# A change to a kernel

A Trainium2 kernel in raw Bass for eight cores. Each change is traced through the code before it is run; then its result is given, and at the end why.

## The inputs

From the reference program:

~~~python
D_MODEL = 1024
BATCH = 32
SEQ = 256
DEPTH = 1
DEC_BATCH = 8
DEC_SEQ = 4096
PAST_LEN = 512
GRID_W = 64
D_RNN = 1024
RNN_HEADS = 16
RNN_HEAD_DIM = D_RNN // RNN_HEADS
CONV_W = 4
CONV_LEFT = 2
LRU_C = 8.0
D_GMLP = 1024
GMLP_GROUPS = 8
GMLP_GROUP_DIM = D_GMLP // GMLP_GROUPS
CHUNK = 128
D_FF = 2816
N_MOD = 9
EPS = 1e-6
IN_COLS = 2 * D_RNN + 2 * D_GMLP + 2 * D_MODEL
IN_SPLITS = (D_RNN, 2 * D_RNN, 2 * D_RNN + D_GMLP, 2 * D_RNN + 2 * D_GMLP,
             2 * D_RNN + 2 * D_GMLP + D_MODEL)
kernel_name = "hybrid_rglru_gmlp_diffusion_step"
def setup_inputs(seed: int = 0) -> dict:
    key = jax.random.key(seed)
    ks = jax.random.split(key, 40)
    nrm = lambda k, shape, s: jax.random.normal(k, shape, jnp.float32) * s
    gain = lambda k, shape: 1.0 + 0.02 * jax.random.normal(k, shape, jnp.float32)
    L = DEPTH
    a0 = jax.random.uniform(ks[18], (L, 2, D_RNN), jnp.float32, 0.9, 0.999)
    return {
        "x_prompt": nrm(ks[0], (BATCH, SEQ, D_MODEL), 1.0),
        "x_sample": nrm(ks[1], (DEC_BATCH, DEC_SEQ, D_MODEL), 1.0),
        "state_rnn_fwd": nrm(ks[2], (DEC_BATCH, DEPTH, D_RNN), 1.0),
        "state_rnn_bwd": nrm(ks[3], (DEC_BATCH, DEPTH, D_RNN), 1.0),
        "c": nrm(ks[4], (DEC_BATCH, D_MODEL), 1.0),
        "c_ctx": nrm(ks[5], (D_MODEL,), 1.0),
        "w_mod": nrm(ks[6], (L, D_MODEL, N_MOD * D_MODEL), D_MODEL ** -0.5),
        "b_mod": nrm(ks[7], (L, N_MOD * D_MODEL), 0.02),
        "norm1": gain(ks[8], (L, D_MODEL)),
        "norm2": gain(ks[9], (L, D_MODEL)),
        "norm3": gain(ks[10], (L, D_MODEL)),
        "ff1_gate": nrm(ks[11], (L, D_MODEL, D_FF), D_MODEL ** -0.5),
        "ff1_up": nrm(ks[12], (L, D_MODEL, D_FF), D_MODEL ** -0.5),
        "ff1_down": nrm(ks[13], (L, D_FF, D_MODEL), D_FF ** -0.5),
        "w_in": nrm(ks[14], (L, D_MODEL, IN_COLS), D_MODEL ** -0.5),
        "conv_w": nrm(ks[15], (L, CONV_W, D_RNN), CONV_W ** -0.5),
        "conv_b": nrm(ks[16], (L, D_RNN), 0.02),
        "w_r": nrm(ks[17], (L, 2, RNN_HEADS, RNN_HEAD_DIM, RNN_HEAD_DIM), RNN_HEAD_DIM ** -0.5),
        "b_r": nrm(ks[19], (L, 2, D_RNN), 0.02),
        "w_i": nrm(ks[20], (L, 2, RNN_HEADS, RNN_HEAD_DIM, RNN_HEAD_DIM), RNN_HEAD_DIM ** -0.5),
        "b_i": nrm(ks[21], (L, 2, D_RNN), 0.02),
        "lam": jnp.log(a0 / (1.0 - a0)),
        "gmlp_norm": gain(ks[22], (L, D_GMLP)),
        "w_s": nrm(ks[23], (L, GMLP_GROUPS, CHUNK, CHUNK), CHUNK ** -0.5),
        "b_s": gain(ks[24], (L, GMLP_GROUPS, CHUNK)),
        "w_br": nrm(ks[25], (L, D_RNN, D_MODEL), D_RNN ** -0.5),
        "w_bg": nrm(ks[26], (L, D_GMLP, D_MODEL), D_GMLP ** -0.5),
        "w_out": nrm(ks[27], (L, D_MODEL, D_MODEL), D_MODEL ** -0.5),
        "ff2_gate": nrm(ks[28], (L, D_MODEL, D_FF), D_MODEL ** -0.5),
        "ff2_up": nrm(ks[29], (L, D_MODEL, D_FF), D_MODEL ** -0.5),
        "ff2_down": nrm(ks[30], (L, D_FF, D_MODEL), D_FF ** -0.5),
        "norm_f": gain(ks[31], (D_MODEL,)),
    }
~~~

## The kernel

This version passes the check below. Parts that the changes do not touch are left out, as marked.

~~~python
import contextlib
import math
import numpy as np
import concourse.bass as bass
import concourse.mybir as mybir
from concourse.bass_utils import run_bass_kernel_spmd
F32 = mybir.dt.float32
BF16 = mybir.dt.bfloat16
I32 = mybir.dt.int32
AF = mybir.ActivationFunctionType
ALU = mybir.AluOpType
D = 1024
DFF = 2816
NJ = DFF // 128
NT = 10
EPS = 1e-6
GR = 32
DMABW = 270000.0
SWITCH_BIAS = 6.0
PE_LAT = 0.15
R_C0, R_C1, R_BMOD, R_N1, R_N2, R_N3, R_NF = 0, 8, 16, 88, 96, 104, 112
R_CW, R_CB, R_BR, R_BI, R_LAM, R_SF, R_SB = 128, 160, 168, 184, 200, 216, 224
class Lazy:
    def __init__(self, vb, f):
        self.vb = vb
        self.f = f
    def get(self):
        return self.f(self.vb.b)
# ... lines 29 to 34 left out
def res(x):
    return x.get() if isinstance(x, Lazy) else x
class Prog:
    ENG = ("pe", "act", "dve", "pool", "sp")
# ... lines 39 to 46 left out
    def add(self, eng, emit, reads=(), writes=(), dma=False, dur=0.1, tbl=None, cost=0.0, vbs=()):
# ... lines 48 to 83 left out
        self.ops.append(dict(eng=eng, emit=emit, dma=dma, deps=deps, dur=dur, tbl=tbl, cost=cost, vbs=vbs, t=self.now, i=i,
                             grp=g, first=g is not None and self.first))
    def schedule(self, nbanks, lat, pe_lat, dma_lat, switch, bias):
# ... lines 87 to 108 left out
        def at(e, i):
# ... lines 110 to 127 left out
        while len(order) < n:
# ... lines 129 to 146 left out
            t0, e = best
# ... lines 148 to 166 left out
            dur = op["dur"]
# ... lines 168 to 183 left out
            if op["dma"]:
                st = max(end, dma_free)
# ... lines 186 to 210 left out
    def build(self, nc, stack, dma_ring):
# ... lines 212 to 227 left out
        for i, op in enumerate(ops):
# ... lines 229 to 231 left out
            for d in sorted(op["deps"], reverse=True):
# ... lines 233 to 243 left out
                waits.append(d)
# ... lines 245 to 302 left out
        def _(e):
            run("sp", e)
def build_nc():
    nc = bass.Bass("TRN2", target_bir_lowering=False)
    P = Prog()
    def din(name, shape):
        return nc.dram_tensor(name, list(shape), F32, kind="ExternalInput").ap()
    def dout(name, shape):
        return nc.dram_tensor(name, list(shape), F32, kind="ExternalOutput").ap()
    def dscr(name, shape, dt):
        return nc.dram_tensor(name, list(shape), dt, kind="Internal").ap()
# ... lines 314 to 322 left out
    PIECES = {"mod": (18, 4096), "gu1": (11, 4096), "wd1": (8, 2816), "wx": (2, 4096), "wg": (2, 4096),
              "wv": (2, 4096), "wu": (2, 4096), "f1": (4, 4096), "f2": (4, 4096), "wo": (2, 4096),
              "gu2": (11, 4096), "wd2": (8, 2816)}
    WSRC = {k: din("w_" + k, [n, 128, m]) for k, (n, m) in PIECES.items()}
    WSCR = {k: dscr("s_" + k, [n, 128, m], BF16) for k, (n, m) in PIECES.items() if k != "mod"}
    XA = dscr("XA", [NT, 128, 4096], F32)
# ... lines 329 to 334 stand in the diff
    with contextlib.ExitStack() as top:
        INFO = {}
        cur = [16640]
        def al(name, shape, dt, at=None):
            n = int(np.prod(shape[1:])) * (2 if dt == BF16 else 4)
            off = cur[0] if at is None else at
            if at is None:
                cur[0] += (n + GR - 1) // GR * GR
            h = nc.alloc_sbuf_tensor_at(name, list(shape), dt, offset=off)
            INFO[h[:].name] = (off, 2 if dt == BF16 else 4)
            return h
        PS = top.enter_context(nc.psum_tensor("PS", [128, 8, 512], F32))
        psname = PS[:].name
        def keys(ap):
            if isinstance(ap, Lazy):
                return [("vb", ap.vb.i)]
            st = ap.ap
            row = st[0][0]
            lo = hi = ap.offset % row
            for step, n in st[1:]:
                d = step * (n - 1)
                if d < 0:
                    lo += d
                else:
                    hi += d
            base, sz = INFO[ap.name]
            return range((base + lo * sz) // GR, (base + hi * sz + sz - 1) // GR + 1)
        def ks(*aps):
            out = []
            for a in aps:
                if a is not None and not isinstance(a, (int, float)):
                    out.extend(keys(a))
            return out
        def vbs(*aps):
# ... lines 369 to 379 left out
        def bank(v):
            return Lazy(v, lambda b: PS[:, b, :])
        def bankc(v, lo, hi):
            return Lazy(v, lambda b: PS[:, b, lo:hi])
        def mm(out, pairs, rd, start=True, stop=True, claim=(), before=None):
            def emit(e):
# ... lines 386 to 394 left out
        def act(out, in_, func, bias=None, scale=None, accum=None, claim=()):
            def emit(e):
                kw = {}
                if bias is not None:
                    kw["bias"] = bias
                if scale is not None:
                    kw["scale"] = scale
                if accum is not None:
                    kw["accum_out"] = accum
                return e.activation(out=out, in_=res(in_), func=func, **kw)
            P.add("act", emit, ks(in_, bias, scale), ks(out, accum, *claim), dur=0.17 + 0.00085 * cols(out) + (0.1 if bias is not None else 0.0),
                  tbl=TSET[func], vbs=vbs(in_))
        def tt(eng, out, in0, in1, op):
            P.add(eng, lambda e: e.tensor_tensor(out=out, in0=res(in0), in1=res(in1), op=op), ks(in0, in1), ks(out),
                  dur=0.15 + 0.00104 * cols(out), vbs=vbs(in0, in1))
        def ts(eng, out, in0, s1, s2, op0, op1=None):
            if op1 is None:
                P.add(eng, lambda e: e.tensor_scalar(out=out, in0=res(in0), scalar1=s1, scalar2=None, op0=op0), ks(in0, s1), ks(out),
                      dur=0.15 + 0.0008 * cols(out), vbs=vbs(in0))
            else:
                P.add(eng, lambda e: e.tensor_scalar(out=out, in0=res(in0), scalar1=s1, scalar2=s2, op0=op0, op1=op1),
                      ks(in0, s1, s2), ks(out), dur=0.15 + 0.0008 * cols(out), vbs=vbs(in0))
        def stt(out, in0, scalar, in1, op0, op1):
            P.add("dve", lambda e: e.scalar_tensor_tensor(out=out, in0=res(in0), scalar=scalar, in1=res(in1), op0=op0, op1=op1),
                  ks(in0, scalar, in1), ks(out), dur=0.18 + 0.0011 * cols(out), vbs=vbs(in0, in1))
        def cp(eng, out, in_):
            P.add(eng, lambda e: e.tensor_copy(out=out, in_=res(in_)), ks(in_), ks(out), dur=0.12 + 0.0005 * cols(out), vbs=vbs(in_))
        def memset(eng, ap, val):
            P.add(eng, lambda e: e.memset(ap, val), (), ks(ap), dur=0.1 + 0.0005 * cols(ap))
        ISSUE = {"sp": 0.08, "act": 0.08, "pool": 0.9}
        def dcost(ap, scale):
            sz = 2 if ap.dtype == BF16 else 4
            n = 1
            for _, m in ap.ap:
                n *= m
            return n * sz * scale / DMABW
        def ld(eng, out, in_, r=(), cast=False):
            P.add(eng, lambda e: e.dma_start(out=out, in_=in_), list(r), ks(out), dma=True, dur=ISSUE[eng],
                  cost=dcost(out, 2.6 if cast else 1.0))
        def st(eng, out, in_, w=()):
            P.add(eng, lambda e: e.dma_start(out=out, in_=in_), ks(in_), list(w), dma=True, dur=ISSUE[eng], cost=dcost(in_, 1.0))
        XG = [al("XG%d" % i, [128, 8, 512], F32) for i in range(2)]
        XM = al("XM", [128, 8, 512], BF16)
        HM = al("HM", [128, 8, 512], BF16)
        YG = al("YG", [128, 8, 512], BF16)
        ZB = al("ZB", [128, 8, 512], BF16)
        SQ = al("SQ", [128, 8, 512], BF16)
        NW = 4
        WR = [al("WR%d" % i, [128, 4096], BF16) for i in range(NW)]
        off = lambda t: INFO[t[:].name][0]
        hoff = [cur[0], cur[0] + NJ * 1024]
        H = [al("H%d" % i, [128, NJ, 512], BF16) for i in range(2)]
        M2 = [al("M2%d" % i, [128, 8, 512], F32, at=hoff[i]) for i in range(2)]
        VN = [al("VN%d" % i, [128, 4, D], BF16, at=hoff[i]) for i in range(2)]
        UT = [al("UT%d" % i, [128, 512], F32, at=hoff[0] + 8192 + 2048 * i) for i in range(4)]
        soff = cur[0]
        cur[0] = soff + 25344
        class Pool:
            def __init__(self, tag, spec):
                self.r = {}
                for nm, (n, cols, dt, at) in spec.items():
                    sz = cols * (2 if dt == BF16 else 4)
                    self.r[nm] = [al("%s%s%d" % (tag, nm, i), [128, cols], dt, at=at + sz * i) for i in range(n)]
                self.i = {nm: 0 for nm in spec}
            def get(self, nm):
                i = self.i[nm]
                self.i[nm] = i + 1
                return self.r[nm][i % len(self.r[nm])]
        o = hoff[1]
        PF = Pool("F", {"TH": (8, 520, F32, o), "TI": (8, 520, F32, o + 16640), "BB": (3, 520, F32, o + 33280),
                        "XC": (3, 520, F32, o + 39520), "XCB": (2, 528, BF16, o + 45760), "HF": (3, 512, F32, o + 39520)})
        assert o + 47872 <= cur[0]
# ... lines 467 to 479 stand in the diff
        NTMP = 4
        TMP = [al("TMP%d" % i, [128, 512], F32) for i in range(NTMP)]
        BD = al("BD", [128, 2, 2, 8, 128], BF16)
        GVB = al("GVB", [128, D], F32)
        WST = al("WST", [128, 8, 128], BF16)
        BSH = al("BSH", [2, 8, 128], BF16)
# ... lines 486 to 494 left out
        ONES = al("ONES", [128, 128], BF16)
# ... lines 496 to 510 left out
        def temp():
            t = TMP[tcnt[0] % NTMP]
            tcnt[0] += 1
            return t
# ... lines 515 to 523 left out
        def piece(kind, idx, first=False):
# ... lines 525 to 543 left out
        def mod_group(i, slots=None, stage=None):
            b = nb()
            for h in range(2):
# ... lines 547 to 560 left out
                def emit(e, w=w, h=h):
# ... lines 562 to 577 left out
        def norm_sq(xg, hh):
            act(SQ[:, 4 * hh:4 * hh + 4, :], xg[:, 4 * hh:4 * hh + 4, :], AF.Square)
        def norm_mm():
            b = nb()
            mm(bank(b), [(ONES[:], SQ[:, m, :]) for m in range(8)], [SQ[:], ONES[:]])
            return b
        rcnt = [0]
        def norm_rs(b, rs):
            rcnt[0] += 1
            P.grp, P.first = ("R", rcnt[0]), True
            act(rs[:], bank(b), AF.Ln, bias=EPSC[:, 0:1], scale=1.0 / D)
            P.first = False
            act(rs[:], rs[:], AF.Exp, scale=-0.5)
            P.grp = None
        def norm_apply(t, xg, k, rs, out, m, tm=None):
            c_ = cond(t)
            tm = temp() if tm is None else tm
            stt(tm[:], xg[:, m, :], NS[:, c_, k, m:m + 1], rs[:], ALU.mult, ALU.mult)
            act(out[:, m, :], tm[:], AF.Identity, bias=sh_ap(c_, k, m))
        def pos_add(t, xg, m):
            if t >= 8:
                return
            v = xg[:, m, :].rearrange("p (a b) -> p a b", b=64)
            if m < 4:
                tv = TAB[:, m, 8 * t:8 * t + 8].unsqueeze(2).broadcast_to([128, 8, 64])
            else:
                tv = TAB[:, m - 4, :].unsqueeze(1).broadcast_to([128, 8, 64])
            tt("dve", v, v, tv, ALU.add)
        def ff_gu(which, tiles, first):
            hold = {}
            def step(j):
# ... lines 609 to 612 left out
                for (xm, h) in tiles:
# ... lines 614 to 617 left out
                    for (b, a) in ((bg, 0), (bu, 1)):
                        mm(bank(b), [(wv[:, a, kc, jj * 128:(jj + 1) * 128], xm[:, kc, :]) for kc in range(8)], [w[:], xm[:]],
                           claim=(sg[:],) if a == 0 else (), before=bg if a == 1 else None)
# ... lines 621 to 623 left out
        def ff_d(which, tiles, first):
            def step(m):
                w = piece("wd%d" % which, m, first)
                for (t, xg, h) in tiles:
                    b = nb()
                    cut = NJ - 3 if m == 0 else NJ
                    mm(bank(b), [(w[:, j * 128:(j + 1) * 128], h[:, j, :]) for j in range(cut)],
                       [w[:, 0:2816], h[:, 0:cut, :]], stop=(cut == NJ))
                    if cut < NJ:
                        mm(bank(b), [(w[:, j * 128:(j + 1) * 128], h[:, j, :]) for j in range(cut, NJ)],
                           [w[:, 0:2816], h[:, cut:NJ, :]], start=False)
                    stt(xg[:, m, :], bank(b), GH[:, cond(t), 0 if which == 1 else 2, m:m + 1], xg[:, m, :], ALU.mult, ALU.add)
            return [(4.75 * len(tiles), lambda m=m: step(m)) for m in range(8)]
# ... lines 637 to 644 left out
        def wx_slice(pl, c, first):
            sl = pl.get("WX")
            i, q = c // 4, c % 4
            src = slice(q * 1024, (q + 1) * 1024)
            if first:
                ld("pool", sl[:], WSRC["wx"][i][:, src], cast=True)
                st("sp", WSCR["wx"][i][:, src], sl[:], [("W", "wx", i, q)])
            else:
                ld("sp", sl[:], WSCR["wx"][i][:, src], [("W", "wx", i, q)])
            return sl, 0
        def conv(pl, p, c, hm, w, o, jobs):
            b = nb()
            xc = pl.get("XC")
            xcb = pl.get("XCB")
            mm(bank(b), [(w[:, o + kc * 128:o + (kc + 1) * 128], hm[:, kc, :]) for kc in range(8)], [w[:, o:o + 1024], hm[:]],
               claim=(xc[:, 0:512],))
            W = width(p)
            tap = lambda k: vt(R_CW + 8 * k + c)
            if p < 8:
                act(xc[:, 0:512], bank(b), AF.Identity, bias=vt(R_CB + c), scale=tap(3))
                if p == 7:
                    ts("dve", xc[:, 512:513], bankc(b, 511, 512), tap(2), vt(R_CB + c), ALU.mult, ALU.add)
                for k in (2, 1, 0):
                    n0 = 3 - k
                    stt(xc[:, n0:512], bankc(b, 0, 512 - n0), tap(k), xc[:, n0:512], ALU.mult, ALU.add)
                    if p == 7 and k < 2:
                        stt(xc[:, 512:513], bankc(b, 510 + k - 1, 510 + k), tap(k), xc[:, 512:513], ALU.mult, ALU.add)
                    if p > 0:
                        stt(xc[:, 0:n0], XRC[:, c, k:3], tap(k), xc[:, 0:n0], ALU.mult, ALU.add)
                if p < 7:
                    cp("dve", XRC[:, c, 0:3], bankc(b, 509, 512))
            else:
                act(xc[:, 0:512], bank(b), AF.Identity, bias=vt(R_CB + c), scale=tap(2))
                x3 = xc[:, 0:512].rearrange("p (s l) -> p s l", l=256)
                for k, lo, hi in ((1, 1, 256), (0, 2, 256), (3, 0, 255)):
                    stt(x3[:, :, lo:hi], Lazy(b, lambda q, k=k, lo=lo, hi=hi: PS[:, q, :].rearrange("p (s l) -> p s l", l=256)[:, :, lo + k - 2:hi + k - 2]),
                        tap(k), x3[:, :, lo:hi], ALU.mult, ALU.add)
            act(xcb[:, 0:W], xc[:, 0:W], AF.Copy)
            jobs[(p, c)] = (xc, xcb)
        def gate(pl, p, c, d, xcv, jobs, s0=0, W=512):
            xc, xcb = xcv
            dc = 8 * d + c
            th = pl.get("TH")
            ti = pl.get("TI")
            spans = [(0, 512)] + ([(512, 513)] if W > 512 else [])
            for lo, hi in spans:
# ... lines 691 to 697 stand in the diff
            W = j["W"]
            stt(j["ti"][:, 0:W], j["ti"][:, 0:W], 1.0, j["xc"], ALU.add, ALU.mult)
        def ex1(pl, j, g):
            W, dc = j["W"], j["dc"]
            A = j["th"][:, 0:W]
            j["bb"] = pl.get("BB")
            P.grp, P.first = g, True
            act(A, A, AF.Exp, bias=L4[:, dc:dc + 1], scale=L4[:, dc:dc + 1], claim=(j["bb"][:, 0:W],))
            P.grp, P.first = None, False
            j["g"] = g
            stt(j["bb"][:, 0:W], A, 0.99999994, A, ALU.min, ALU.mult)
        def ex2(j):
            B = j["bb"][:, 0:j["W"]]
            P.grp = j["g"]
            act(B, B, AF.Ln, bias=ONEC[:, 0:1], scale=-1.0)
            P.grp = None
        def ex3(j):
            B = j["bb"][:, 0:j["W"]]
            P.grp = j["g"]
            act(B, B, AF.Exp, bias=LNH[:, 0:1], scale=0.5)
            P.grp = None
        def bx(j):
            W = j["W"]
            tt("dve", j["bb"][:, 0:W], j["bb"][:, 0:W], j["ti"][:, 0:W], ALU.mult)
        def scan(out, a, b, init):
            P.add("dve", lambda e: e.tensor_tensor_scan(out=out, data0=a, data1=b, initial=init, op0=ALU.mult, op1=ALU.add),
                  ks(a, b, init), ks(out), dur=0.2 + 0.0021 * cols(out))
        def scan_f(p, c, j):
            bb, A, W, h = j["bb"], j["th"], j["W"], j["ti"]
            if p < 8:
                s0 = 1 if p == 0 else 0
                init = vt(R_SF + c) if p == 0 else CAR[:, 0, c:c + 1]
                scan(h[:, s0:W], A[:, s0:W], bb[:, s0:W], init)
                if p < 7:
                    cp("dve", CAR[:, 0, c:c + 1], h[:, W - 1:W])
            else:
                for s_ in range(2):
                    q = slice(256 * s_, 256 * s_ + 256)
                    scan(h[:, q], A[:, q], bb[:, q], 0.0)
                cp("dve", STF[:, 2 * (p - 8):2 * (p - 8) + 2, c], h[:, 0:512].rearrange("p (s l) -> p s l", l=256)[:, :, 255])
        def scan_b(p, c, j):
            bb, A, h = j["bb"], j["th"], j["ti"]
            if p < 8:
                init = vt(R_SB + c) if p == 7 else CAR[:, 1, c:c + 1]
                scan(h[:, 0:512][:, ::-1], A[:, 0:512][:, ::-1], bb[:, 0:512][:, ::-1], init)
                if p > 0:
                    cp("dve", CAR[:, 1, c:c + 1], h[:, 0:1])
            else:
                for s_ in range(2):
                    q = slice(256 * s_, 256 * s_ + 256)
                    scan(h[:, q][:, ::-1], A[:, q][:, ::-1], bb[:, q][:, ::-1], 0.0)
                cp("dve", STB[:, 2 * (p - 8):2 * (p - 8) + 2, c], h[:, 0:512].rearrange("p (s l) -> p s l", l=256)[:, :, 0])
        def yr(c, jb, hf, g):
            bb = jb["ti"][:, 0:512]
            tt("dve", bb, bb, hf, ALU.add)
            tt("dve", g[:, c, :], g[:, c, :], bb, ALU.mult)
        clock = [0.0]
        def weave(main, sides):
            sides = sorted(sides, key=lambda x: x[0])
            k = 0
            t = 0.0
            t0 = clock[0]
            for dur, f in main:
                while k < len(sides) and sides[k][0] <= t:
                    P.now = t0 + sides[k][0]
                    sides[k][1]()
                    k += 1
                P.now = t0 + t
                f()
                t += dur
            while k < len(sides):
                P.now = t0 + sides[k][0]
                sides[k][1]()
                k += 1
            clock[0] = t0 + t
            P.now = clock[0]
        tk8 = lambda t: t[:].rearrange("p a b -> p (a b)")
        def ld_x(t, xg, r=()):
            ld("sp", tk8(xg), xin[t], r)
        def st_xa(eng, t, xg):
            st(eng, XA[t], tk8(xg), [("XA", t)])
# ... lines 779 to 782 left out
        def ld_hm(t):
            ld("sp", tk8(HM), HMS[t], [("HM", t)])
        def norm_sides(t, k, xg, rs, out, tq0, tq1, tm, ta, da, own=True):
            r = [] if tq0 is None else [(tq0, lambda: norm_sq(xg, 0))]
            r += [(tq1, lambda: norm_sq(xg, 1)), (tm, lambda: norm_rs(norm_mm(), rs))]
            for m in range(8):
                r.append((ta + da * m, lambda m=m: norm_apply(t, xg, k, rs, out, m, SQT[m % 4] if own else None)))
            return r
        def final_sides(t, xg, rs, tq0, tq1, tm, ta, da):
            def yf(m):
                stt(xg[:, m, :], xg[:, m, :], VT[:, R_NF + m:R_NF + m + 1], rs[:], ALU.mult, ALU.mult)
            r = [(tq0, lambda: norm_sq(xg, 0)), (tq1, lambda: norm_sq(xg, 1)), (tm, lambda: norm_rs(norm_mm(), rs))]
            for m in range(8):
                r.append((ta + da * m, lambda m=m: yf(m)))
            for q in range(4 if t == 0 else 1):
                n = 2 if t == 0 else 8
                r.append((ta + da * (q * n + n - 0.5), lambda q=q, n=n: st("sp" if t == 0 else "pool", yout[t][:, q * n * 512:(q + 1) * n * 512],
                                                                           xg[:, q * n:(q + 1) * n, :].rearrange("p a b -> p (a b)"), [("Y", t, q)])))
            return r
        def TC(t, i, hm, yg, gg, xg):
            return dict(t=t, vn=VN[i], m2=M2[i], hm=hm, yg=yg, gg=gg, xg=xg)
        def gr_steps(Ts, first):
            held = {}
            def step(T, c):
                if c not in held:
                    held[c] = held[c + 1] = held[c + 2] = held[c + 3] = piece("wg", c // 4, first)
                w = held[c]
                o = (c % 4) * 1024
                b = nb()
# ... lines 812 to 818 stand in the diff
                if "w" not in held:
                    held["w"] = [piece("wv", 0, first), piece("wv", 1, first)]
                hm, vn = T["hm"], T["vn"]
                gvs = []
                r = 4 * (T["t"] % 2) + n
                for h in range(2):
                    w = held["w"][h]
                    b = nb()
                    gv = temp()
                    mm(bank(b), [(hm[:, kc, n * 128:(n + 1) * 128], w[:, kc * 512:(kc + 1) * 512]) for kc in range(8)],
                       [hm[:], w[:]], claim=(gv[:],))
                    act(gv[:], bank(b), AF.Gelu_apprx_tanh)
                    act(vn[:, n, h * 512:(h + 1) * 512], gv[:], AF.Square, accum=SSV[:, 2 * r + h:2 * r + h + 1])
                    gvs.append(gv)
                tt("dve", RSV[:, r:r + 1], SSV[:, 2 * r:2 * r + 1], SSV[:, 2 * r + 1:2 * r + 2], ALU.add)
                ts("dve", RSV[:, r:r + 1], RSV[:, r:r + 1], 1.0 / D, EPS, ALU.mult, ALU.add)
                tt("pool", RSV[:, r:r + 1], RSV[:, r:r + 1], NEGH[:, 0:1], ALU.pow)
                for h in range(2):
                    stt(vn[:, n, h * 512:(h + 1) * 512], gvs[h][:], RSV[:, r:r + 1], GVB[:, h * 512:(h + 1) * 512], ALU.mult, ALU.mult)
            return [(3.5, lambda T=T, n=n: step(T, n)) for n in range(4) for T in Ts]
        def u_steps(Ts, first):
            held = {}
            gu = {}
            lag = 3 if len(Ts) == 1 else 1
            def um(T, g):
                if g % 4 == 0 and (g, "w") not in held:
                    held["w"] = piece("wu", g // 4, first)
                    held[(g, "w")] = 1
                w = held["w"]
                o = (g % 4) * 1024
# ... lines 849 to 854 stand in the diff
                b = nb()
                vn = T["vn"]
                def emit(e):
                    e.matmul(PS[:, b.b, :].rearrange("p (a b) -> p a b", b=128), lhsT=ONES[0:2, :],
                             rhs=BSH[0:2, g, :].unsqueeze(1).broadcast_to([2, 4, 128]), start=True, stop=False)
                    ins = None
                    for n in range(4):
# ... lines 862 to 868 stand in the diff
                    for T in Ts:
                        um(T, g)
                if 0 <= g - lag < 8:
                    for T in Ts:
                        mix(T, g - lag)
            return [(2.4 * len(Ts), lambda g=g: step(g)) for g in range(8 + lag)]
        def f_steps(loop, Ts, first):
            held = {}
            kind = "f1" if loop == 1 else "f2"
            def step(T, f):
                if f % 2 == 0 and f not in held:
                    held[f] = held[f + 1] = piece(kind, f // 2, first)
                w = held[f]
                hm, m2 = T["hm"], T["m2"]
# ... lines 883 to 885 left out
                ta = temp()
                mm(bank(bg), [(w[:, o + kc * 128:o + (kc + 1) * 128], hm[:, kc, :]) for kc in range(8)], [w[:], hm[:]], claim=(ta[:],))
                o += 1024
                src = T["yg"] if loop == 1 else T["gg"]
                mm(bank(bo), [(w[:, o + kc * 128:o + (kc + 1) * 128], src[:, kc, :]) for kc in range(8)], [w[:], src[:]], before=bg)
                act(ta[:], bank(bg), AF.Tanh, scale=0.5)
                if loop == 1:
                    stt(m2[:, f, :], ta[:], 1.0, bank(bo), ALU.add, ALU.mult)
# ... lines 894 to 898 left out
        def out_steps(Ts, first):
            held = {}
            def step(T, m):
                if m % 4 == 0 and m not in held:
                    held[m] = held[m + 1] = held[m + 2] = held[m + 3] = piece("wo", m // 4, first)
                w = held[m]
                xg = T["xg"]
                o = (m % 4) * 1024
                b = nb()
                mg = T["yg"]
                mm(bank(b), [(w[:, o + kc * 128:o + (kc + 1) * 128], mg[:, kc, :]) for kc in range(8)], [w[:], mg[:]])
                stt(xg[:, m, :], bank(b), GH[:, cond(T["t"]), 1, m:m + 1], xg[:, m, :], ALU.mult, ALU.add)
# ... lines 911 to 930 left out
        for nm, at in (("0", off(BD)), ("1", off(GVB)), ("2", soff + 16384), ("3", off(HM))):
            STQ.append(al("STQ" + nm, [128, 2048], F32, at=at))
        P.now = 6.0
# ... lines 934 to 966 left out
        for m in range(8):
            norm_apply(8, XG[0], 0, RS[0], XM, m)
        P.now = 6.0
        for m in range(8):
            norm_apply(9, XG[1], 0, RS[1], YG, m, SQT[m % 4])
        def bsh():
            ld("sp", GVB[0:1, :], bs_d[:, :])
            hi = BSH[0:1, :, :].rearrange("o g p -> o (g p)")
            cp("dve", hi, GVB[0:1, :])
            lo = TMP[0]
            lob = al("BSLO", [1, D], BF16, at=INFO[lo[:].name][0])
            tt("dve", lob[:], GVB[0:1, :], hi, ALU.subtract)
            st("sp", BSHS[0:1, :], hi, ["BSHS0"])
            st("sp", BSHS[1:2, :], lob[:], ["BSHS1"])
        def consts():
            ld("sp", BSH[:].rearrange("o g p -> o (g p)"), BSHS[:, :], ["BSHS0", "BSHS1"])
            ld("sp", GVB[:], gvb_d[:, :])
            ld("pool", WST[:].rearrange("p g q -> p (g q)"), wst_d[:, :])
            for d in range(2):
                ld("pool", BD[:, d].rearrange("p a c n -> p (a c n)"), bd_d[d])
        T8 = TC(8, 0, HM, YG, ZB, XG[1])
        T9 = TC(9, 1, XM, SQ, G9, XG[0])
        sides = [(60, lambda: ld_x(0, XGT, ks(H[1][:, 7, :]))),
                 (45, lambda: mod_group(2)), (100, lambda: mod_group(3)), (140, lambda: mod_group(4))]
# ... lines 991 to 1028 stand in the diff
        def c_e1(k):
            for j in jobs(k):
                ex1(PC, j, ("C", k))
        def c_e2(k):
            for j in jobs(k):
# ... lines 1034 to 1067 stand in the diff
        ld_xa(8, XG[1])
        main = f_steps(2, Ts, True) + out_steps(Ts, True)
# ... lines 1070 to 1095 stand in the diff
                        slot = held["w"] = WR[wcnt[0] % NW]
                        wcnt[0] += 1
                        ld("sp", slot[:], WSCR["wx"][c // 4], wx_keys(c // 4))
                    conv(PF, p, c, HM, held["w"], (c % 4) * 1024, J)
                    a, n, s0 = win(p)
                    st("pool", XCS[c][:, a:a + n], J[(p, c)][0][:, s0:s0 + n], [("XC", c, p)])
                def fscan(p, c):
                    j = J[(p, c, 0)]
                    bx(j)
                    scan_f(p, c, j)
                    a, n, s0 = win(p)
                    st("pool", HFS[c][:, a:a + n], j["ti"][:, s0:s0 + n], [("HF", c, p)])
                def fe1(p, c):
                    j = J[(p, c, 0)]
                    ex1(PF, j, (p, GF(p, c), 0 if (p, c, 1) not in J else 1))
                    ex2(j)
                    ex3(j)
                for c in range(8):
                    t0 = 19 + 5.6 * c
                    sides += [(t0, lambda p=p, c=c, held=held: fconv(p, c, held)),
                              (t0 + 7.9, lambda p=p, c=c: gate(PF, p, c, 0, J[(p, c)], J)),
                              (t0 + 12.9, lambda p=p, c=c: ix(J[(p, c, 0)])),
                              (77 + 4.5 * c, lambda p=p, c=c: fe1(p, c)), (82.5 + 4.5 * c, lambda p=p, c=c: fscan(p, c))]
            if A == 3:
                sides.append((40, lambda: mod_group(8)))
# ... lines 1121 to 1129 left out
        Ts = {t: TC(t, 0, HM, YG, ZB, XG[(7 - t) % 2]) for t in range(8)}
# ... lines 1131 to 1134 left out
        sides = norm_sides(7, 1, XG[1], RS[1], HM, None, 0.1, 7, 8, 1.4)
# ... lines 1136 to 1161 left out
        for c in range(8):
            t0 = 36 + 22 * c
# ... lines 1164 to 1173 left out
        HFB = {}
        def b_ldxc(p, c):
            xc = PF.get("XC")
            xcb = PF.get("XCB")
# ... lines 1178 to 1182 left out
        def b_ldhf(p, c):
            hf = HFB[c] = PF.get("HF")
# ... lines 1185 to 1188 left out
        def b_gate(p, c):
            xc, xcb = J[(p, c)]
# ... lines 1191 to 1202 left out
        for A in range(7, -1, -1):
            xg = Ts[A]["xg"]
            main = ff_gu(2, [(XM, H[0])], False) + ff_d(2, [(A, xg, H[0])], False)
            sides = final_sides(A, xg, RS[0], 100, 114, 118, 121, 2.4)
            if A >= 1:
                B = A - 1
                T = Ts[B]
                main += f_steps(1, [T], False) + f_steps(2, [T], False) + out_steps([T], False)
                for c in range(8):
                    t0 = 6 + 8.3 * c
# ... lines 1213 to 1226 left out
def make_in_maps(inputs):
# ... lines 1228 to 1244 left out
    def gu(wg, wu):
# ... lines 1246 to 1269 left out
    for kind, nm in enumerate(("w_r", "w_i")):
# ... lines 1271 to 1317 left out
~~~

## The check

Each version is built for the chip and then run in the instruction-level simulator with its race detector on. The run must end, and the outputs must be finite and agree with the reference within bounds. A version can fail by a data race, a semaphore race, a deadlock, NaN or inf, wrong values, a read of memory that it has not written, or a refusal by the build. The simulator fills memory that was never written with NaN and refuses most reads of bytes that still belong to an earlier tile.

## Change 1, to the kernel above

~~~diff
--- before.py
+++ after.py
@@ -329,6 +329,8 @@
     HMS = dscr("HMS", [NT, 128, 4096], BF16)
     XCS = dscr("XCS", [8, 128, 5120], F32)
     HFS = dscr("HFS", [8, 128, 5120], F32)
+    XC2 = dscr("XC2", [2, 8, 128, 512], F32)
+    HF2 = dscr("HF2", [2, 8, 128, 512], F32)
     XB = dscr("XB", [2, 128, 4096], F32)
     XM3 = dscr("XM3", [3, 128, 4096], BF16)
     BSHS = dscr("BSHS", [2, D], BF16)
@@ -467,13 +469,13 @@
         sq = off(SQ)
         PD = Pool("D", {"TH": (4, 520, F32, soff), "TI": (4, 520, F32, soff + 8320), "BB": (3, 520, F32, soff + 16640),
                         "XC": (2, 520, F32, sq), "XCB": (2, 528, BF16, sq + 4160), "WX": (1, 1024, BF16, soff + 22912)})
-        x0, x1 = off(XG[0]), off(XG[1])
+        x0 = off(XG[0])
+        P0 = Pool("Z", {"TH": (6, 520, F32, o), "TI": (6, 520, F32, o + 12480), "BB": (3, 520, F32, o + 24960),
+                        "XC": (3, 520, F32, o + 31200), "XCB": (2, 528, BF16, o + 37440), "WX": (4, 1024, BF16, o + 39552)})
+        assert o + 47744 <= cur[0]
         PC = Pool("C", {"TH": (4, 520, F32, soff), "TI": (4, 520, F32, soff + 8320), "BB": (4, 520, F32, soff + 16640),
-                        "XC": (3, 520, F32, x0 + 8192), "XCB": (1, 528, BF16, x0 + 14432), "WX": (3, 1024, BF16, hoff[1] + 16384)})
-        PC.r["XC"].append(al("CXC3", [128, 520], F32, at=hoff[0] + 16384))
-        PC.r["WX"].append(al("CWX3", [128, 1024], BF16, at=hoff[0] + 18464))
-        PC.r["XCB"].append(al("CXCB1", [128, 528], BF16, at=hoff[0] + 20512))
-        PC.r["XCB"] += [al("CXCB%d" % (2 + i), [128, 528], BF16, at=x1 + 1056 * i) for i in range(2)]
+                        "XC": (3, 512, F32, hoff[0] + 16384), "HF": (8, 512, F32, off(XG[1])), "XCB": (4, 512, BF16, x0 + 8192)})
+        PC.r["XC"] += [al("CXC%d" % (3 + i), [128, 512], F32, at=(hoff[1] + 16384, x0 + 12288)[i // 3] + 2048 * (i % 3)) for i in range(5)]
         G9 = al("G9", [128, 8, 512], BF16, at=x0)
         XGT = al("XGT", [128, 8, 512], F32, at=soff)
         RS = [al("RS%d" % i, [128, 512], F32) for i in range(2)]
@@ -691,7 +693,7 @@
                 for kind, dst, hb in ((0, th, HBR), (1, ti, HBI)):
                     b = nb()
                     mm(bankc(b, 0, hi - lo), [(BD[:, d, kind, c, :], xcb[:, s0 + lo:s0 + hi])],
-                       [BD[:, d, kind, c, :], xcb[:, s0 + lo:s0 + hi]])
+                       [BD[:, d, kind, c, :], xcb[:, s0 + lo:s0 + hi]], claim=(dst[:, lo:hi],))
                     act(dst[:, lo:hi], bankc(b, 0, hi - lo), AF.Tanh, bias=hb[:, dc:dc + 1], scale=0.5)
             jobs[(p, c, d)] = dict(th=th, ti=ti, W=W, xc=xc[:, s0:s0 + W], dc=dc)
         def ix(j):
@@ -812,7 +814,7 @@
                 hm = T["hm"]
                 mm(bank(b), [(w[:, o + kc * 128:o + (kc + 1) * 128], hm[:, kc, :]) for kc in range(8)], [w[:], hm[:]])
                 act(T["gg"][:, c, :], bank(b), AF.Gelu_apprx_tanh)
-            return [(1.75, lambda T=T, c=c: step(T, c)) for T in Ts for c in range(8)]
+            return [(1.75, lambda T=T, c=c: step(T, c)) for c in range(8) for T in Ts]
         def v_steps(Ts, first):
             held = {}
             def step(T, n):
@@ -849,6 +851,7 @@
                 b = nb()
                 hm = T["hm"]
                 t = gu[(T["t"], g)] = UT[(g * len(Ts) + Ts.index(T)) % 4]
+                gu[(T["t"], g, "b")] = b
                 mm(bank(b), [(w[:, o + kc * 128:o + (kc + 1) * 128], hm[:, kc, :]) for kc in range(8)], [w[:], hm[:]], claim=(t[:],))
                 act(t[:], bank(b), AF.Gelu_apprx_tanh)
             def mix(T, g):
@@ -862,7 +865,7 @@
                         ins = e.matmul(PS[:, b.b, n * 128:(n + 1) * 128], lhsT=vn[:, n, g * 128:(g + 1) * 128],
                                        rhs=WST[:, g, :], start=False, stop=(n == 3))
                     return ins
-                P.add("pe", emit, ks(ONES[:], BSH[:], WST[:], vn[:]), ks(bank(b)), dur=0.5, vbs=(b,))
+                P.add("pe", emit, ks(ONES[:], BSH[:], WST[:], vn[:]) + [("vo", gu[(T["t"], g, "b")].i)], ks(bank(b)), dur=0.5, vbs=(b,))
                 tt("dve", T["yg"][:, g, :], gu[(T["t"], g)][:], bank(b), ALU.mult)
             def step(g):
                 if g < 8:
@@ -991,38 +994,86 @@
         for m in range(8):
             sides.append((90 + 2 * m, lambda m=m: pos_add(0, XGT, m)))
         sides += norm_sides(0, 0, XGT, RS[0], ZB, 108, 112, 118, 122, 3)
-        sides.append((150, lambda: st("sp", XM3[2], tk8(ZB), [("XM3", 2)])))
         sides += [(205, lambda: norm_sq(XG[0], 0))]
         weave(ff_gu(1, [(XM, H[0]), (YG, H[1])], True) + ff_d(1, [(8, XG[0], H[0]), (9, XG[1], H[1])], True), sides)
         STQ.clear()
         bsh()
         consts()
-        norm_sq(XG[0], 1)
-        norm_rs(norm_mm(), RS[0])
+        J = {}
+        WXH = {}
+        TT = (8, 9)
+        HMX = {8: HM, 9: XM}
+        def n2(t, xg, hm):
+            rs = RS[t - 8]
+            if t == 9:
+                norm_sq(xg, 0)
+            norm_sq(xg, 1)
+            norm_rs(norm_mm(), rs)
+            for m in range(8):
+                norm_apply(t, xg, 1, rs, hm, m)
+            st_xa("sp", t, xg)
+        def z_front(c):
+            WXH[c] = wx_slice(P0, c, True)
+            for t in TT:
+                w, o = WXH[c]
+                conv(P0, t, c, HMX[t], w, o, J)
+                st("pool", XC2[t - 8, c], J[(t, c)][0][:, 0:512], [("XC2", t, c)])
+        def z_gates(c):
+            for t in TT:
+                gate(P0, t, c, 0, J[(t, c)], J)
+        def z_ix(c):
+            for t in TT:
+                ix(J[(t, c, 0)])
+        def z_e(c):
+            js = [J[(t, c, 0)] for t in TT]
+            for j in js:
+                ex1(P0, j, ("Z", c))
+            for j in js:
+                ex2(j)
+            for j in js:
+                ex3(j)
+        def z_scan(c):
+            for t in TT:
+                j = J[(t, c, 0)]
+                bx(j)
+                scan_f(t, c, j)
+                st("pool", HF2[t - 8, c], j["ti"][:, 0:512], [("HF2", t, c)])
+        def n1_sides(t, xg, tl, out=XM):
+            r = [(tl, lambda: ld_x(t, xg))]
+            for m in range(8):
+                r.append((50 + 1.4 * m, lambda m=m: pos_add(t, xg, m)))
+            r += norm_sides(t, 0, xg, RS[0], out, 62, 66, 70, 77, 2.2)
+            return r
+        sides = [(0.2, lambda: n2(8, XG[0], HM)), (6, lambda: n2(9, XG[1], XM)), (26, lambda: ld_x(0, XG[1]))]
         for m in range(8):
-            norm_apply(8, XG[0], 1, RS[0], HM, m)
-        st_xa("sp", 8, XG[0])
-        J = {}
-        def GF(p, c):
-            return c // 2
-        WXH = {}
-        def c_front(k):
-            T = (T8, T9)[k % 2]
-            for c in (2 * (k // 2), 2 * (k // 2) + 1):
-                if k % 2 == 0:
-                    WXH[c] = wx_slice(PC, c, True)
-                w, o = WXH[c]
-                conv(PC, T["t"], c, T["hm"], w, o, J)
+            sides.append((44 + 2 * m, lambda m=m: pos_add(0, XG[1], m)))
+        for c in range(8):
+            t0 = 17 + 11 * c
+            sides += [(t0, lambda c=c: z_front(c)), (t0 + 8, lambda c=c: z_gates(c)), (t0 + 13, lambda c=c: z_ix(c)),
+                      (t0 + 15, lambda c=c: z_e(c)), (t0 + 19, lambda c=c: z_scan(c))]
+        sides += n1_sides(1, XG[0], 24, YG)
+        sides += [(96, lambda: st("sp", XM3[2], tk8(YG), [("XM3", 2)]))]
+        sides += [(45, lambda: mod_group(5)), (85, lambda: mod_group(6))]
+        sides.append((101, lambda: norm_sq(XG[1], 0)))
+        weave(ff_gu(1, [(ZB, H[0])], False) + ff_d(1, [(0, XG[1], H[0])], False), sides)
         def kk(k):
             return 8 + k % 2, (2 * (k // 2), 2 * (k // 2) + 1)
+        def c_front(k):
+            t, cs = kk(k)
+            for c in cs:
+                xc = PC.get("XC")
+                xcb = PC.get("XCB")
+                ld("pool", xc[:], XC2[t - 8, c], [("XC2", t, c)])
+                J[(t, c)] = (xc, xcb)
         def c_gates(k):
             t, cs = kk(k)
-            for d in range(2):
-                for c in cs:
-                    gate(PC, t, c, d, J[(t, c)], J)
+            for c in cs:
+                xc, xcb = J[(t, c)]
+                act(xcb[:], xc[:], AF.Copy)
+                gate(PC, t, c, 1, J[(t, c)], J)
         def jobs(k):
             t, cs = kk(k)
-            return [J[(t, c, d)] for d in range(2) for c in cs]
+            return [J[(t, c, 1)] for c in cs]
         def c_ix(k):
             for j in jobs(k):
                 ix(j)
@@ -1034,34 +1085,28 @@
                 ex2(j)
             for j in jobs(k):
                 ex3(j)
+        CHF = {}
+        def c_hf(k):
+            t, cs = kk(k)
+            for c in cs:
+                hf = CHF[(t, c)] = PC.get("HF")
+                ld("pool", hf[:], HF2[t - 8, c], [("HF2", t, c)])
         def c_scan(k):
             t, cs = kk(k)
             for j in jobs(k):
                 bx(j)
             for c in cs:
-                scan_f(t, c, J[(t, c, 0)])
+                scan_b(t, c, J[(t, c, 1)])
             for c in cs:
-                scan_b(t, c, J[(t, c, 1)])
-        def c_yr(k):
-            t, cs = kk(k)
-            for c in cs:
-                yr(c, J[(t, c, 1)], J[(t, c, 0)]["ti"][:, 0:512], (T8, T9)[k % 2]["gg"])
-        def n9():
-            norm_sq(XG[1], 0)
-            norm_sq(XG[1], 1)
-            norm_rs(norm_mm(), RS[1])
-            for m in range(8):
-                norm_apply(9, XG[1], 1, RS[1], XM, m)
-            st_xa("sp", 9, XG[1])
-        sides = [(2, n9), (1, lambda: c_front(0)), (9, lambda: c_gates(0)), (13, lambda: c_ix(0))]
-        for c in range(8):
-            t0 = 17 + 22 * c
-            sides += [(t0, lambda c=c: c_e1(c)), (t0 + 3.5, lambda c=c: c_e2(c)), (t0 + 9, lambda c=c: c_scan(c)),
-                      (t0 + 12, lambda c=c: c_yr(c))]
-            if c < 7:
-                sides += [(t0 + 3, lambda c=c: c_front(c + 1)), (t0 + 13, lambda c=c: c_gates(c + 1)),
-                          (t0 + 18, lambda c=c: c_ix(c + 1))]
-        sides += [(100, lambda: mod_group(5)), (150, lambda: mod_group(6)), (180, lambda: mod_group(7))]
+                yr(c, J[(t, c, 1)], CHF[(t, c)][:], (T8, T9)[k % 2]["gg"])
+        sides = [(0.5, lambda: st_xa("pool", 0, XG[1]))]
+        sides += norm_sides(0, 1, XG[1], RS[0], YG, None, 0.1, 5, 6, 1.4, False)
+        sides += [(18, lambda: st("pool", HMS[0], tk8(YG), [("HM", 0)]))]
+        for k in range(8):
+            t0 = 4 + 17 * k
+            sides += [(t0 - 36, lambda k=k: c_front(k)), (t0, lambda k=k: c_gates(k)), (t0 + 4, lambda k=k: c_ix(k)),
+                      (t0 + 6, lambda k=k: c_e1(k)), (t0 + 9, lambda k=k: c_e2(k)), (t0 - 20, lambda k=k: c_hf(k)), (t0 + 14, lambda k=k: c_scan(k))]
+        sides += [(40, lambda: mod_group(7))]
         Ts = [T8, T9]
         main = gr_steps(Ts, True) + v_steps(Ts, True) + u_steps(Ts, True) + f_steps(1, Ts, True)
         weave(main, sides)
@@ -1070,26 +1115,23 @@
         sides = [(56.5, lambda: ld_xa(9, XG[0])), (56.6, lambda: ld("sp", tk8(XM), XM3[2], [("XM3", 2)]))]
         sides += [(72, lambda: st("pool", XB[0], tk8(XG[1]), [("XB", 0)]))]
         weave(main, sides)
-        def n1_sides(t, xg, tl):
-            r = [(tl, lambda: ld_x(t, xg))]
-            for m in range(8):
-                r.append((50 + 1.4 * m, lambda m=m: pos_add(t, xg, m)))
-            r += norm_sides(t, 0, xg, RS[0], XM, 62, 66, 70, 77, 2.2)
-            return r
-        for A in range(8):
+        def GF(p, c):
+            return c // 2
+        for A in range(1, 8):
             xg = XG[A % 2]
             xo = XG[1 - A % 2]
             p = A - 1
             main = ff_gu(1, [(XM, H[0])], False) + ff_d(1, [(A, xg, H[0])], False)
-            if A == 0:
-                sides = norm_sides(8, 2, XG[1], RS[0], HM, 0.1, 0.2, 4, 6, 1.2, False) + norm_sides(9, 2, XG[0], RS[1], ZB, 4.1, 4.2, 8, 16, 1.2)
-                sides += [(17, lambda: st("pool", XM3[0], tk8(HM), [("XM3", 0)])), (26, lambda: st("pool", XM3[1], tk8(ZB), [("XM3", 1)])), (0.1, lambda: st("pool", XB[1], tk8(XG[0]), [("XB", 1)])),
-                          (28, lambda: ld_x(0, XG[0]))]
+            if A == 1:
+                sides = norm_sides(8, 2, XG[1], RS[0], YG, 0.1, 0.2, 4, 6, 1.2, False) + norm_sides(9, 2, XG[0], RS[1], ZB, 4.1, 4.2, 8, 16, 1.2)
+                sides += [(17, lambda: st("pool", XM3[0], tk8(YG), [("XM3", 0)])), (26, lambda: st("pool", XM3[1], tk8(ZB), [("XM3", 1)])), (0.1, lambda: st("pool", XB[1], tk8(XG[0]), [("XB", 1)])),
+                          (0.05, lambda: ld_hm(0)), (28, lambda: ld_x(1, XG[1]))]
                 for m in range(8):
-                    sides.append((40 + 1.2 * m, lambda m=m: pos_add(0, XG[0], m)))
+                    sides.append((40 + 1.2 * m, lambda m=m: pos_add(1, XG[1], m)))
             else:
                 sides = norm_sides(p, 1, xo, RS[1], HM, None, 0.1, 5, 6, 1.4)
                 sides += [(0.2, lambda p=p, xo=xo: st_xa("pool", p, xo)), (18, lambda p=p: st_hm(p, HM))]
+            if A >= 1:
                 held = {}
                 def fconv(p, c, held):
                     if c % 4 == 0:
~~~

### Trace

1. The diff, in order.
 - DRAM scratch `XC2` and `HF2` is added, [2, 8, 128, 512] F32.
 - Pool `P0` is laid at `o = hoff[1]`. `PC` is re-laid: `XC` with 3 + 5 slots, `HF` with 8 slots at `off(XG[1])`, `XCB` with 4 at `x0 + 8192`.
 - `gate` gains `claim=(dst[:, lo:hi],)`.
 - `gr_steps` alternates tiles inside each c.
 - `um` records bank b, and `mix` reads a `("vo", ...)` key.
 - The context forward scan moves into a new weave with tile 0's FF1 (`n2`, `z_*`, `n1_sides`). The store of `XM3[2]` now comes from `YG`.
 - The next weave has `c_front`, `c_gates`, `c_hf` and `c_scan` for the backward direction, plus `norm_sides(0, 1, XG[1], ...)`.
 - The FF1 loop starts at A = 1, loads `HM` from `HMS[0]`, and x tile 1 into `XG[1]`.

2. Space in `P0`. TH takes 6 × 2080 = 12480 and TI the same, ending at 24960. BB adds 6240 (31200), XC 6240 (37440), XCB 2112 (39552), and WX 4 × 2048 (47744). The limit is 22528 + 25344 = 47872, so the assert holds with 128 bytes over.

3. Space in `PC`. The first three XC slots run from hoff[0]+16384 to +22528, above UT (8192 to 16384). XC 3 to 5 run from hoff[1]+16384 to +22528, above M2[1]. XC 6 and 7 lie at x0+12288 to x0+16384, XCB at x0+8192 to x0+12288, and G9 in the first 8192 bytes of x0. These are disjoint. HF takes 8 × 2048 = 16384, which is all of `XG[1]`; slot i is exactly `XG[1][:, i, :]`.

4. Who orders these overlays? `ks` turns operands into 32-byte granules, so an overlay's accesses meet the same keys. Dependences therefore follow the order of `P.add` calls. That order is fixed by `weave`: `sides = sorted(sides, key=lambda x: x[0])`, emitted while `sides[k][0] <= t`. A write emitted too early is then ordered, not racing, and the later reader sees the new bytes.

5. Rotation of `P0` XC (3 slots), two per c. `z_front(c)` stands at t0 = 17 + 11c, `z_gates` at t0 + 8, `z_ix` at t0 + 13.
 - c = 0, time 17: tile 8 takes slot 0, tile 9 slot 1.
 - Time 25: the gates for c = 0 read xcb slots 0 and 1.
 - c = 1, time 28: tile 8 takes slot 2, tile 9 takes slot 3 % 3 = 0.
 - Time 30: `z_ix(0)` runs `stt(j["ti"]..., 1.0, j["xc"], ALU.add, ALU.mult)` with `xc=xc[:, s0:s0 + W]`, slot 0 for tile 8.
 Does anything put `z_ix(0)` before the conv of (9, 1)? The sort puts 28 before 30, whatever the length of the main steps. So slot 0 holds conv output of tile 9, c = 1 when the input gate of tile 8, c = 0 is multiplied.

6. Middle and last trips. For c = 3, slots are 6 % 3 = 0 and 7 % 3 = 1; `z_front(4)` takes 2 and 0 at 61, and `z_ix(3)` is at 63. The same clobber happens for tile 8. For c = 7 no front follows, so it is right. Tile 8's forward recurrence is thus fed the wrong signal for c = 0 to 6. The store to XC2 is made inside `z_front`, so XC2 is right; the store to HF2 and `STF` in `scan_f` carry the error.

7. XCB (2 slots) and the other rings of `P0`. Gates at t0 + 8 precede the next front at t0 + 11, so xcb closes. TH and TI have 6 slots, hence three values of c; the scan at t0 + 19 precedes `z_gates(c + 3)` at t0 + 41. BB: `z_e(c)` at t0 + 15, `z_scan(c)` at t0 + 19, and the next `z_e` at t0 + 26, so it closes.

8. Does tile 0 survive in `XG[1]`? It is loaded at 26, and FF1 `ff_d` adds to it. `norm_sq(XG[1], 0)` is at 101. The second weave holds `(0.5, st_xa("pool", 0, XG[1]))`, norm_sq half 1 at 0.1, and norm_apply at 6 + 1.4m.
 In the same list, `(t0 - 20, c_hf(k))` has t0 = 4 + 17k. For k = 0 that is -16, which sorts ahead of both. `c_hf(0)` executes `ld("pool", hf[:], HF2[0, c], ...)` for c = 0, 1 into HF slots 0 and 1, which step 3 gives as `XG[1][:, 0:2, :]`.

9. Consequence of step 8. The store of `XA[0]` is emitted after that load and reads bytes the load wrote, so rows m = 0, 1 of tile 0's residual become HF2 values. `norm_apply` for m = 0, 1 reads them also, and `HMS[0]` receives them. `c_hf(1)` at 1 similarly replaces m = 2, 3 before norm_apply at 8.8 and 10.2. All bytes were written by `z_scan`, so the values are finite and no unwritten memory is read.

10. Remaining hunks.
 - `YG` for tile 1: norm_apply ends at 77 + 15.4 = 92.4 and the store is at 96; the second weave then writes tile 0's norm into YG, stored at 18, before `u_steps` (start at 56) writes it.
 - `gr_steps` writes gg c = 0, 1 of both tiles by 7, and `c_scan(0)` with `yr` is at 18, so this closes.
 - A = 1 loads `HM` from `HMS[0]` with its key; the loop's `xg = XG[1]` matches `ld_x(1, XG[1])`.
 - The `("vo", ...)` key's writer lies in lines left out; it adds only a dependence to an earlier-emitted matmul, so a cycle is not visible.
 - `claim` names the act's own destination, legal SBUF bytes.
 - DMA into SBUF from F32 scratch to F32 tiles needs no cast, which agrees with the Trainium skill's DMA page, where casts are tied to the GpSimd queue.

11. Weighing. No race is seen, since granule keys order every overlay by program order. Steps 5 and 8 are each certain on every schedule and give finite, wrong data: tile 8's forward state output, and tile 0's residual channels. Both reach outputs at full scale. A hang in the left-out bank assignment would come earlier, but nothing printed shows one. The forecast is wrong values.

Verdict before the run: it gives wrong values (chance of passing: 3 in 100).

### Result

The version read memory that it had not written, or went out of bounds.

~~~text
RuntimeError: Attempt to read data for sbuf tensor XG1_44 (id: 7) accessed memory that's potentially conflicting with
  - CHF0_146 (line 345, 
~~~

## Trying a fix

Step 8 found it: `CHF0_146` is HF slot 0, filled by `c_hf(0)` at -16 over `XG1_44`, whose tile 0 the store at 0.5 and the norm until 15.8 still read. Step 5's early overwrite of a `P0` XC slot, which this refusal hid, is mended too.

~~~diff
--- before.py
+++ after.py
@@ -1050,5 +1050,5 @@
         for c in range(8):
             t0 = 17 + 11 * c
-            sides += [(t0, lambda c=c: z_front(c)), (t0 + 8, lambda c=c: z_gates(c)), (t0 + 13, lambda c=c: z_ix(c)),
+            sides += [(t0, lambda c=c: z_front(c)), (t0 + 8, lambda c=c: z_gates(c)), (t0 + 10, lambda c=c: z_ix(c)),
                       (t0 + 15, lambda c=c: z_e(c)), (t0 + 19, lambda c=c: z_scan(c))]
         sides += n1_sides(1, XG[0], 24, YG)
@@ -1106,5 +1106,5 @@
             t0 = 4 + 17 * k
             sides += [(t0 - 36, lambda k=k: c_front(k)), (t0, lambda k=k: c_gates(k)), (t0 + 4, lambda k=k: c_ix(k)),
-                      (t0 + 6, lambda k=k: c_e1(k)), (t0 + 9, lambda k=k: c_e2(k)), (t0 - 20, lambda k=k: c_hf(k)), (t0 + 14, lambda k=k: c_scan(k))]
+                      (t0 + 6, lambda k=k: c_e1(k)), (t0 + 9, lambda k=k: c_e2(k)), (max(t0 - 20, 16), lambda k=k: c_hf(k)), (t0 + 14, lambda k=k: c_scan(k))]
         sides += [(40, lambda: mod_group(7))]
         Ts = [T8, T9]
~~~

The first HF loads now stand at 16, after the last `norm_apply` at 15.8 and before `c_scan(0)` at 18; eight slots hold four values of k, so the ring closes. `z_ix(c)` at t0 + 10 precedes the next front at t0 + 11. No space is added. What remains open is the left-out bank assignment and the left-out prefetch of tile 2 into `XG[0]`, which must follow tile 9's norm, ending at 24.4. A pass is more likely than not. Chance of passing: 72 in 100.

The patched version passed the check.

The pass confirms the two moves together; neither hunk ran alone, and the patched version was not run on a chip. The patch cures both ordering faults. It gives up only the early HF loads for k = 0 and k = 1, now at 16 instead of -16 and 1. The forecast's "prefetch of tile 2 into `XG[0]`" was a guess at left-out lines. The printed code shows no other place to mend.

## Why change 1 failed

The deciding rule comes from the check and the message: the simulator refuses most reads, as the earlier tile, of bytes last written under another tensor's name, however well the two accesses are ordered. Before the change, the `PC` overlays on `XG[1]` were XCB slots 2 and 3, first written by `c_front(1)` at 20, after `n9` at 2 had made its reads.

The second fault has its own rule: a ring slot may be written for its next use only after its last reader is emitted. The keys order a too early overwrite and do not prevent it.

A chip's results would be wrong as well (not run): by the code, channel groups m = 0, 1 of tile 0's stored residual would be `HF2` values, and its normalised groups m = 0 to 3 would be computed from such values.

The trace in hindsight. Steps 8 and 9 reached the cause, but step 9 closed it wrongly with "so the values are finite and no unwritten memory is read". That treats bytes written under another name as safe. The simulator "refuses most reads of bytes that still belong to an earlier tile", here of bytes last written as `CHF0_146`, and that refusal ends the run before any output can be compared, so step 11's forecast of wrong values does not hold. Step 9 is also loose on the writer: the `XG[1]` bytes were last written by the `ld` in `c_hf`, while the stores in `z_scan` filled `HF2`.

Step 5's second fault recounts correctly. It stays inside one tensor name, so that refusal would not see it, and its effect on the values was not run.

To carry over. When a new pool overlays a live buffer under another name, compare the emission time of the first write to each of its slots, a load or a computed result, for the first indices too, with the last read of the old tile on those bytes. If the write comes first, this simulator refuses most such reads even when the dependences are ordered.
